# Last unit of the expert sum on token tile 1: the final expert split between TensorE and VectorE, with a new column order through the closing norm, gate, residual and store

A Trainium2 kernel in raw Bass, reviewed for correctness before it was run.

## The reference

~~~python
import jax
import jax.numpy as jnp
from jax import lax
import numpy as np
D_MODEL = 2048
BATCH = 1
SEQ = 256
DEPTH = 1
NSA_HEADS = 16
NSA_GROUPS = 4
NSA_HEADS_PER_GROUP = NSA_HEADS // NSA_GROUPS
NSA_HEAD_DIM = 64
NSA_ROPE_DIM = NSA_HEAD_DIM // 4
CMP_BLOCK = 32
CMP_STRIDE = 16
CMP_HIDDEN = 256
SEL_BLOCK = 64
SEL_TOPK = 16
WINDOW = 512
N_NSA_BRANCHES = 3
MLA_HEADS = 16
MLA_Q_RANK = 512
MLA_KV_RANK = 256
MLA_NOPE_DIM = 64
MLA_ROPE_DIM = 32
MLA_V_DIM = 64
PEER_HEADS = 8
PEER_N_KEYS = 128
PEER_N_EXPERTS = PEER_N_KEYS * PEER_N_KEYS
PEER_QUERY_DIM = 256
PEER_TOPK = 16
PEER_TOKEN_BLOCK = 128
N_BRANCHES = 2
ROPE_THETA = 500000.0
NORM_EPS = 1e-6
Q_BLOCK = 128
SEL_Q_BLOCK = 32
NEG_INF = -1e30
FORCE_BONUS = 1e4
IN_SIZES = (NSA_HEADS * NSA_HEAD_DIM,
            N_NSA_BRANCHES * 2 * NSA_GROUPS * NSA_HEAD_DIM,
            N_NSA_BRANCHES * NSA_HEADS,
            MLA_Q_RANK,
            MLA_KV_RANK,
            MLA_ROPE_DIM,
            N_BRANCHES * D_MODEL)
IN_COLS = sum(IN_SIZES)
kernel_name = 'hybrid_nsa_mla_peer_block'
def rms_norm(x, g):
    xf = x.astype(jnp.float32)
    y = xf * lax.rsqrt(jnp.mean(xf * xf, axis=-1, keepdims=True) + NORM_EPS)
    return (y * g.astype(jnp.float32)).astype(x.dtype)
def masked_softmax(s, mask):
    s = jnp.where(mask, s.astype(jnp.float32), NEG_INF)
    return jax.nn.softmax(s, axis=-1) * mask
def apply_rope(x, positions, rot_dim):
    half = rot_dim // 2
    inv_freq = ROPE_THETA ** (-jnp.arange(half, dtype=jnp.float32) * (2.0 / rot_dim))
    ang = positions.astype(jnp.float32)[:, :, None] * inv_freq
    cos = jnp.cos(ang)[:, :, None, :]
    sin = jnp.sin(ang)[:, :, None, :]
    xr = x[..., :rot_dim].astype(jnp.float32)
    x1, x2 = xr[..., :half], xr[..., half:]
    rot = jnp.concatenate([x1 * cos - x2 * sin, x2 * cos + x1 * sin], axis=-1)
    return jnp.concatenate([rot.astype(x.dtype), x[..., rot_dim:]], axis=-1)
def map_query_blocks(fn, seq_len, block):
    starts = jnp.arange(seq_len // block, dtype=jnp.int32) * block
    out = lax.map(fn, starts)
    def merge(a):
        a = jnp.moveaxis(a, 0, 1)
        return a.reshape((a.shape[0], seq_len) + a.shape[3:])
    return jax.tree_util.tree_map(merge, out)
def compress_blocks(kraw, pe, w1, b1, w2):
    B, T, G, d = kraw.shape
    n_cmp = (T - CMP_BLOCK) // CMP_STRIDE + 1
    idx = jnp.arange(n_cmp)[:, None] * CMP_STRIDE + jnp.arange(CMP_BLOCK)[None, :]
    blk = kraw[:, idx] + pe[:, None, :]
    blk = jnp.transpose(blk, (0, 1, 3, 2, 4)).reshape(B, n_cmp, G, CMP_BLOCK * d)
    return jax.nn.gelu(blk @ w1 + b1) @ w2
def nsa_attention(q_in, kv_in, gate_in, positions, cmp_pe, cmp_w1, cmp_b1, cmp_w2):
    B, T, _ = q_in.shape
    dt = q_in.dtype
    G, R, d = NSA_GROUPS, NSA_HEADS_PER_GROUP, NSA_HEAD_DIM
    scale = d ** -0.5
    q = apply_rope(q_in.reshape(B, T, NSA_HEADS, d), positions, NSA_ROPE_DIM).reshape(B, T, G, R, d)
    kv = kv_in.reshape(B, T, N_NSA_BRANCHES, 2, G, d)
    k_cmp = compress_blocks(apply_rope(kv[:, :, 0, 0], positions, NSA_ROPE_DIM),
                            cmp_pe[0], cmp_w1[0], cmp_b1[0], cmp_w2[0])
    v_cmp = compress_blocks(kv[:, :, 0, 1], cmp_pe[1], cmp_w1[1], cmp_b1[1], cmp_w2[1])
    k_sel = apply_rope(kv[:, :, 1, 0], positions, NSA_ROPE_DIM)
    v_sel = kv[:, :, 1, 1]
    k_win = apply_rope(kv[:, :, 2, 0], positions, NSA_ROPE_DIM)
    v_win = kv[:, :, 2, 1]
    n_cmp = k_cmp.shape[1]
    n_sel = T // SEL_BLOCK
    n_top = min(SEL_TOPK, n_sel)
    cmp_start = jnp.arange(n_cmp, dtype=jnp.int32) * CMP_STRIDE
    cmp_end = cmp_start + CMP_BLOCK - 1
    sel_start = jnp.arange(n_sel, dtype=jnp.int32) * SEL_BLOCK
    overlap = ((cmp_start[:, None] < sel_start[None, :] + SEL_BLOCK)
               & (cmp_end[:, None] >= sel_start[None, :])).astype(jnp.float32)
    blk_id = jnp.arange(n_sel, dtype=jnp.int32)
    k_blk = jnp.transpose(k_sel.reshape(B, n_sel, SEL_BLOCK, G, d), (0, 3, 1, 2, 4))
    v_blk = jnp.transpose(v_sel.reshape(B, n_sel, SEL_BLOCK, G, d), (0, 3, 1, 2, 4))
    b_ix = jnp.arange(B)[:, None, None, None]
    g_ix = jnp.arange(G)[None, None, :, None]
    in_blk = jnp.arange(SEL_BLOCK, dtype=jnp.int32)
    def cmp_sel_block(s):
        qb = lax.dynamic_slice_in_dim(q, s, SEL_Q_BLOCK, axis=1)
        t = s + jnp.arange(SEL_Q_BLOCK, dtype=jnp.int32)
        sc = jnp.einsum('bqgrd,bngd->bgrqn', qb, k_cmp) * scale
        p_cmp = masked_softmax(sc, cmp_end[None, :] <= t[:, None])
        o_cmp = jnp.einsum('bgrqn,bngd->bqgrd', p_cmp.astype(dt), v_cmp)
        imp = jnp.einsum('bgrqn,ns->bqgs', p_cmp, overlap)
        t_blk = t // SEL_BLOCK
        forced = ((blk_id[None, :] == 0) | (blk_id[None, :] == t_blk[:, None])
                  | (blk_id[None, :] == t_blk[:, None] - 1))
        valid = sel_start[None, :] <= t[:, None]
        imp = jnp.where(valid[None, :, None, :], imp + FORCE_BONUS * forced[None, :, None, :], NEG_INF)
        _, sel = lax.top_k(imp, n_top)
        kg = k_blk[b_ix, g_ix, sel]
        vg = v_blk[b_ix, g_ix, sel]
        tok = sel[..., None] * SEL_BLOCK + in_blk
        smask = (tok <= t[None, :, None, None, None]).reshape(B, SEL_Q_BLOCK, G, 1, n_top * SEL_BLOCK)
        ss = jnp.einsum('bqgrd,bqgkld->bqgrkl', qb, kg) * scale
        p_sel = masked_softmax(ss.reshape(B, SEL_Q_BLOCK, G, R, n_top * SEL_BLOCK), smask)
        o_sel = jnp.einsum('bqgrm,bqgmd->bqgrd', p_sel.astype(dt),
                           vg.reshape(B, SEL_Q_BLOCK, G, n_top * SEL_BLOCK, d))
        return o_cmp, o_sel
    k_pad = jnp.pad(k_win, ((0, 0), (WINDOW, 0), (0, 0), (0, 0)))
    v_pad = jnp.pad(v_win, ((0, 0), (WINDOW, 0), (0, 0), (0, 0)))
    def win_block(s):
        qb = lax.dynamic_slice_in_dim(q, s, Q_BLOCK, axis=1)
        kb = lax.dynamic_slice_in_dim(k_pad, s, WINDOW + Q_BLOCK, axis=1)
        vb = lax.dynamic_slice_in_dim(v_pad, s, WINDOW + Q_BLOCK, axis=1)
        t = s + jnp.arange(Q_BLOCK, dtype=jnp.int32)
        j = s - WINDOW + jnp.arange(WINDOW + Q_BLOCK, dtype=jnp.int32)
        band = (j[None, :] >= 0) & (j[None, :] <= t[:, None]) & (t[:, None] - j[None, :] < WINDOW)
        sc = jnp.einsum('bqgrd,bkgd->bqgrk', qb, kb) * scale
        p = masked_softmax(sc, band[None, :, None, None, :])
        return jnp.einsum('bqgrk,bkgd->bqgrd', p.astype(dt), vb)
    o_cmp, o_sel = map_query_blocks(cmp_sel_block, T, SEL_Q_BLOCK)
    o_win = map_query_blocks(win_block, T, Q_BLOCK)
    g = jax.nn.sigmoid(gate_in.astype(jnp.float32)).astype(dt).reshape(B, T, G, R, N_NSA_BRANCHES)
    o = g[..., 0:1] * o_cmp + g[..., 1:2] * o_sel + g[..., 2:3] * o_win
    return o.reshape(B, T, NSA_HEADS * d)
def mla_attention(c_q, c_kv, k_r, positions, q_norm_g, w_q_up, kv_norm_g, w_kv_up):
    B, T, _ = c_q.shape
    dt = c_q.dtype
    H = MLA_HEADS
    scale = (MLA_NOPE_DIM + MLA_ROPE_DIM) ** -0.5
    q = (rms_norm(c_q, q_norm_g) @ w_q_up).reshape(B, T, H, MLA_NOPE_DIM + MLA_ROPE_DIM)
    q_nope = q[..., :MLA_NOPE_DIM]
    q_rope = apply_rope(q[..., MLA_NOPE_DIM:], positions, MLA_ROPE_DIM)
    kv = (rms_norm(c_kv, kv_norm_g) @ w_kv_up).reshape(B, T, H, MLA_NOPE_DIM + MLA_V_DIM)
    k_nope = kv[..., :MLA_NOPE_DIM]
    v = kv[..., MLA_NOPE_DIM:]
    k_rope = apply_rope(k_r[:, :, None, :], positions, MLA_ROPE_DIM)[:, :, 0]
    key_pos = jnp.arange(T, dtype=jnp.int32)
    def mla_block(s):
        qn = lax.dynamic_slice_in_dim(q_nope, s, Q_BLOCK, axis=1)
        qr = lax.dynamic_slice_in_dim(q_rope, s, Q_BLOCK, axis=1)
        t = s + jnp.arange(Q_BLOCK, dtype=jnp.int32)
        sc = (jnp.einsum('bqhd,bkhd->bhqk', qn, k_nope)
              + jnp.einsum('bqhd,bkd->bhqk', qr, k_rope)) * scale
        p = masked_softmax(sc, (key_pos[None, :] <= t[:, None])[None, None])
        return jnp.einsum('bhqk,bkhd->bqhd', p.astype(dt), v)
    o = map_query_blocks(mla_block, T, Q_BLOCK)
    return o.reshape(B, T, H * MLA_V_DIM)
def token_mixer(h, positions, w_in, cmp_pe, cmp_w1, cmp_b1, cmp_w2, mla_q_norm_g, mla_w_q_up,
                mla_kv_norm_g, mla_w_kv_up, w_branch_nsa, w_branch_mla, w_out):
    B, T, _ = h.shape
    dt = h.dtype
    proj = h @ w_in
    parts = []
    off = 0
    for n in IN_SIZES:
        parts.append(proj[..., off:off + n])
        off += n
    q_nsa, kv_nsa, g_nsa, c_q, c_kv, k_r, g_merge = parts
    o_nsa = nsa_attention(q_nsa, kv_nsa, g_nsa, positions, cmp_pe, cmp_w1, cmp_b1, cmp_w2)
    o_mla = mla_attention(c_q, c_kv, k_r, positions, mla_q_norm_g, mla_w_q_up, mla_kv_norm_g, mla_w_kv_up)
    gates = jax.nn.sigmoid(g_merge.astype(jnp.float32)).astype(dt).reshape(B, T, N_BRANCHES, D_MODEL)
    merged = gates[:, :, 0] * (o_nsa @ w_branch_nsa) + gates[:, :, 1] * (o_mla @ w_branch_mla)
    return merged @ w_out
def peer_ffn(h, w_q, sub_keys, u, v):
    B, T, D = h.shape
    dt = h.dtype
    half = PEER_QUERY_DIM // 2
    qry = (h @ w_q).reshape(B, T, PEER_HEADS, 2, half)
    s = jnp.einsum('bthpd,hpnd->bthpn', qry, sub_keys).astype(jnp.float32)
    s1, i1 = lax.top_k(s[:, :, :, 0], PEER_TOPK)
    s2, i2 = lax.top_k(s[:, :, :, 1], PEER_TOPK)
    n_cand = PEER_TOPK * PEER_TOPK
    cand_s = (s1[..., :, None] + s2[..., None, :]).reshape(B, T, PEER_HEADS, n_cand)
    cand_i = (i1[..., :, None] * PEER_N_KEYS + i2[..., None, :]).reshape(B, T, PEER_HEADS, n_cand)
    top_s, pos = lax.top_k(cand_s, PEER_TOPK)
    expert = jnp.take_along_axis(cand_i, pos, axis=-1)
    gate = jax.nn.softmax(top_s, axis=-1).astype(dt)
    n_tok = B * T
    n_pick = PEER_HEADS * PEER_TOPK
    hf = h.reshape(n_tok, D)
    ef = expert.reshape(n_tok, n_pick)
    gf = gate.reshape(n_tok, n_pick)
    def expert_block(s0):
        hs = lax.dynamic_slice_in_dim(hf, s0, PEER_TOKEN_BLOCK, 0)
        es = lax.dynamic_slice_in_dim(ef, s0, PEER_TOKEN_BLOCK, 0)
        gs = lax.dynamic_slice_in_dim(gf, s0, PEER_TOKEN_BLOCK, 0)
        act = jax.nn.gelu(jnp.einsum('cd,ced->ce', hs, u[es]))
        return jnp.einsum('ce,ced->cd', gs * act, v[es])
    starts = jnp.arange(n_tok // PEER_TOKEN_BLOCK, dtype=jnp.int32) * PEER_TOKEN_BLOCK
    y = lax.map(expert_block, starts)
    return y.reshape(B, T, D)
def setup_inputs(seed: int = 0) -> dict:
    key = jax.random.key(seed)
    ks = jax.random.split(key, 26)
    L, D = DEPTH, D_MODEL
    def nrm(k, shape, scale):
        return jax.random.normal(k, shape, jnp.float32) * scale
    def gain(k, shape):
        return 1.0 + 0.01 * jax.random.normal(k, shape, jnp.float32)
    offset = jax.random.randint(ks[2], (BATCH, 1), 0, 1024, dtype=jnp.int32)
    nsa_w = NSA_HEADS * NSA_HEAD_DIM
    mla_w = MLA_HEADS * MLA_V_DIM
    return {
        'x': nrm(ks[0], (BATCH, SEQ, D), 1.0),
        'c': nrm(ks[1], (BATCH, D), 1.0),
        'positions': offset + jnp.arange(SEQ, dtype=jnp.int32)[None, :],
        'ada_w': nrm(ks[3], (L, D, 6 * D), 0.5 * D ** -0.5),
        'ada_b': nrm(ks[4], (L, 6 * D), 0.02),
        'attn_pre_g': gain(ks[5], (L, D)),
        'attn_post_g': gain(ks[6], (L, D)),
        'w_in': nrm(ks[7], (L, D, IN_COLS), D ** -0.5),
        'cmp_pe': nrm(ks[8], (L, 2, CMP_BLOCK, NSA_HEAD_DIM), 0.1),
        'cmp_w1': nrm(ks[9], (L, 2, CMP_BLOCK * NSA_HEAD_DIM, CMP_HIDDEN), (CMP_BLOCK * NSA_HEAD_DIM) ** -0.5),
        'cmp_b1': nrm(ks[10], (L, 2, CMP_HIDDEN), 0.02),
        'cmp_w2': nrm(ks[11], (L, 2, CMP_HIDDEN, NSA_HEAD_DIM), CMP_HIDDEN ** -0.5),
        'mla_q_norm_g': gain(ks[12], (L, MLA_Q_RANK)),
        'mla_w_q_up': nrm(ks[13], (L, MLA_Q_RANK, MLA_HEADS * (MLA_NOPE_DIM + MLA_ROPE_DIM)), MLA_Q_RANK ** -0.5),
        'mla_kv_norm_g': gain(ks[14], (L, MLA_KV_RANK)),
        'mla_w_kv_up': nrm(ks[15], (L, MLA_KV_RANK, MLA_HEADS * (MLA_NOPE_DIM + MLA_V_DIM)), MLA_KV_RANK ** -0.5),
        'w_branch_nsa': nrm(ks[16], (L, nsa_w, D), nsa_w ** -0.5),
        'w_branch_mla': nrm(ks[17], (L, mla_w, D), mla_w ** -0.5),
        'w_out': nrm(ks[18], (L, D, D), D ** -0.5),
        'ffn_pre_g': gain(ks[19], (L, D)),
        'ffn_post_g': gain(ks[20], (L, D)),
        'peer_w_q': nrm(ks[21], (L, D, PEER_HEADS * PEER_QUERY_DIM), D ** -0.5),
        'peer_sub_keys': nrm(ks[22], (L, PEER_HEADS, 2, PEER_N_KEYS, PEER_QUERY_DIM // 2), (PEER_QUERY_DIM // 2) ** -0.5),
        'peer_u': nrm(ks[23], (L, PEER_N_EXPERTS, D), D ** -0.5),
        'peer_v': nrm(ks[24], (L, PEER_N_EXPERTS, D), D ** -0.5),
    }
def reference(x, c, positions, ada_w, ada_b, attn_pre_g, attn_post_g, w_in, cmp_pe, cmp_w1, cmp_b1,
              cmp_w2, mla_q_norm_g, mla_w_q_up, mla_kv_norm_g, mla_w_kv_up, w_branch_nsa, w_branch_mla,
              w_out, ffn_pre_g, ffn_post_g, peer_w_q, peer_sub_keys, peer_u, peer_v):
    for l in range(DEPTH):
        mod = jax.nn.silu(c) @ ada_w[l] + ada_b[l]
        sh_a, sc_a, g_a, sh_f, sc_f, g_f = [m[:, None, :] for m in jnp.split(mod, 6, axis=-1)]
        h = rms_norm(x, attn_pre_g[l]) * (1 + sc_a) + sh_a
        y = token_mixer(h, positions, w_in[l], cmp_pe[l], cmp_w1[l], cmp_b1[l], cmp_w2[l],
                        mla_q_norm_g[l], mla_w_q_up[l], mla_kv_norm_g[l], mla_w_kv_up[l],
                        w_branch_nsa[l], w_branch_mla[l], w_out[l])
        x = x + g_a * rms_norm(y, attn_post_g[l])
        h = rms_norm(x, ffn_pre_g[l]) * (1 + sc_f) + sh_f
        y = peer_ffn(h, peer_w_q[l], peer_sub_keys[l], peer_u[l], peer_v[l])
        x = x + g_f * rms_norm(y, ffn_post_g[l])
    return x
_drawn_inputs = setup_inputs
def setup_inputs(seed=0):
    import zlib
    import numpy as np
    out = dict(_drawn_inputs(seed))
    spreads = {}
    factors = {'attn_pre_g': 3.453,
     'attn_post_g': 3.31,
     'cmp_b1': 2.934,
     'mla_q_norm_g': 6.545,
     'mla_kv_norm_g': 4.095,
     'ffn_post_g': 8.0}
    for name, (base, spread) in spreads.items():
        noise = np.random.default_rng([zlib.crc32(name.encode()), seed]).standard_normal(out[name].shape)
        drawn = base * np.exp(spread * noise) if base else spread * noise
        out[name] = jnp.asarray(drawn.astype(out[name].dtype))
    for name, factor in factors.items():
        out[name] = (out[name] * factor).astype(out[name].dtype)
    return out
~~~

## The kernel before

This version passed the check below.

Parts that the change does not touch are left out, as marked.

~~~python
from contextlib import ExitStack
import numpy as np
import concourse.bass as bass
from concourse import mybir
ALU = mybir.AluOpType
ACT = mybir.ActivationFunctionType
AX_X = mybir.AxisListType.X
F32 = mybir.dt.float32
F32R = mybir.dt.float32r
I32 = mybir.dt.int32
U32 = mybir.dt.uint32
P = 128
D = 2048
SEQ = 256
NT = SEQ // P
KD = D // P
NC = 512
HEADS, GROUPS, HD = 16, 4, 64
RPG = HEADS // GROUPS
PAIRS = HEADS // 2
NROPE, MROPE = 16, 32
CB, CS, CH = 32, 16, 256
NCMP = (SEQ - CB) // CS + 1
MQ, MKV, MN = 512, 256, 64
MD = MN + MROPE
# ... lines 26 to 32 left out
EPS = 1e-6
NEG = -1e30
NSA_SCALE = HD ** -0.5
MLA_SCALE = MD ** -0.5
PH, NK, TOPK = 8, 128, 16
RING = 8
RING0 = 5
BATCH = 4
WSLOTS = 8
W2SLOTS = 4
ADA_SLOTS = 4
NSEG = 6
TWO_PI = 2.0 * np.pi
PI_PARTS = (6.28125, 0.0019340515136718750, 1.2556659146e-06)
MAGIC = 12582912.0
PI_CLAMP = 3.1415925
class Chain:
    def __init__(self, eng, sem):
        self.eng, self.sem, self.n, self.i, self.step = eng, sem, 0, None, 0
    def did(self, ins):
        ins.then_inc(self.sem, 1)
        self.n += 1
# ... lines 55 to 65 left out
def build(nc, x, c, positions, ada_w, ada_b, attn_pre_g, attn_post_g, w_in, cmp_pe, cmp_w1, cmp_b1, cmp_w2,
          mla_q_norm_g, mla_w_q_up, mla_kv_norm_g, mla_w_kv_up, w_branch_nsa, w_branch_mla, w_out,
          ffn_pre_g, ffn_post_g, peer_w_q, peer_sub_keys, peer_u, peer_v, out):
    mod_dram = nc.dram_tensor("mod_rows", [4, D], F32).ap()
# ... lines 70 to 79 left out
    with ExitStack() as ctx:
        def sem(name):
            return ctx.enter_context(nc.semaphore(name))
        KW = 256
        AR, WR, PR, GR, ER, FR, ACCR, IR, SR, TR = 16, 32, 27, 32, 32, 32, 8, 8, 6, 4
        total = AR + WR + PR + GR + ER + FR + ACCR + IR + SR + TR
        arena_at = -(-nc.sbuf_base // 32) * 32
        arena = ctx.enter_context(nc.sbuf_tensor("arena", [P, total * KW], F32))
# ... lines 88 to 158 left out
        X = [at(o_g, D), at(o_g + 16 * KW, D)]
# ... lines 160 to 190 left out
        def sb(name, shape, dt=F32):
            return ctx.enter_context(nc.sbuf_tensor(name, shape, dt))
# ... lines 193 to 238 left out
        PS = ctx.enter_context(nc.psum_tensor("PS", [P, 8, 512], F32))
# ... lines 240 to 285 left out
        sst_ready, top_ready, gexp_ready, idx_ready, idx_taken = (sem("sst_ready"), sem("top_ready"), sem("gexp_ready"),
                                                                  sem("idx_ready"), sem("idx_taken"))
        u_in = [sem(f"u_in{i}") for i in range(RING)]
        v_in = [sem(f"v_in{i}") for i in range(RING)]
        u0_free, v0_free = sem("u0_free"), sem("v0_free")
        u_free, v_free = sem("u_free"), sem("v_free")
        gelu_ready, coef_ready, diag_ready, y_ready = sem("gelu_ready"), sem("coef_ready"), sem("diag_ready"), sem("y_ready")
        y_scaled, sq_done = sem("y_scaled"), sem("sq_done")
        out_ready, out_stored = sem("out_ready"), sem("out_stored")
        MAIN = (2, 3, 4, 0, 1, 5)
        QTRS = D // NC
        STEPS = tuple((k, 2) for k in range(0, KD, 2))
        PARTS = 4
        MOD_BANK, ADA_NSA = (3, 5, 5, 0), 2 * KD - 8
        WIDE45, WIDE23, TAILS = range(3)
        FIRST = []
        for q, (k0, s) in enumerate(STEPS):
            early = s if q == len(STEPS) - 1 else s // 2
            FIRST += [(q, WIDE45, k0 + k) for k in range(s)] + [(q, WIDE23, k0 + k) for k in range(early)]
            FIRST += [(q, TAILS, k0 + k) for k in range(0, s, 2)] + [(q, WIDE23, k0 + k) for k in range(early, s)]
        FIRST_TILES = len(FIRST)
        def first_done(q, kind):
            return max(m + 1 for m, f in enumerate(FIRST) if f[0] == q and f[1] == kind)
        CH_QUP, CH_KVUP, CH_GATE = HEADS * MD // NC, HEADS * 2 * MN // NC, 8
        TAIL0 = len(MAIN) * NC
        TAIL = GM0 - TAIL0
        W_C3, W_C4, W_CMP, W_G0 = 40, 48, 56, 64
        W_QUP = W_G0 + 6 * 8
        W_KVUP = W_QUP + CH_QUP * 2
        W_G5 = W_KVUP + CH_KVUP
        W_BR = W_G5 + 2 * 8
        GATES = (0, 6, 1, 2, 3, 4, 5, 7)
        MIX = 3 * 4 * 8
        def w2_landed(i):
            return 16 * (len(range(i % W2SLOTS, W_BR + MIX, WSLOTS)) + i // W2SLOTS + 1)
        def gate_tile(c_):
            return W_G0 + 8 * c_ if c_ < 6 else W_G5 + 8 * (c_ - 6)
        TB_H = 8
        TURN_AT, SK_AT = (20, 22, 36, 38), (40, 42, 44, 46)
        Q_AT = ((73, 82, MIX, MIX + 2), (82, 88, MIX, MIX + 2))
        SC_AT = ((74, 85, MIX + 1, MIX + 3), (85, 91, MIX + 1, MIX + 3))
        QUERIES, NARROW = 64, 16
        GATE_F_AT = (40, 44)
        LAST_OUT = 4
        LAST_PE, LAST_DVE = tuple(range(TOPK - 3)) + (TOPK - 1,), (TOPK - 3, TOPK - 2)
        POOL_GATED = 3
        NSA_UNITS = PAIRS * 2
        UNITS = NSA_UNITS + PAIRS
        OUTS = GROUPS + PAIRS
        LAG = 4
        SLOTS = PH * TOPK + LAG
        FIRST1 = 5
        MIX1 = FIRST1 + 2 * UNITS + 8
        def unit_slot(n):
            return FIRST1 + (2 * n if n <= NSA_UNITS else 2 * n + 4)
        def head_slot(p, hh):
            return unit_slot(NSA_UNITS + p) - 2 + hh if p else FIRST1 + hh
        NORM = MIX1 + 63 // 2
        H2_SLOT = NORM + 7
        def mix_slot(i):
            if i < 64:
                return MIX1 + i // 2
            return H2_SLOT + 1 + (i - 64) // 2 if i < MIX else H2_SLOT + 17 + i - MIX
        TOPK_AT, GEXP_AT = (1, 4, 7, 10), 8
        ROW0 = 2 * KD
# ... lines 351 to 354 left out
        ADA_FIRST = [(q, j, 4 * 2 // s) for q, (k0, s) in enumerate(STEPS) for j in range(0, KD, 4 * 2 // s)]
        TURNS = [(q, t) for t in range(NT) for q in range(QTRS)]
# ... lines 357 to 367 left out
        def _(sp):
# ... lines 369 to 374 left out
            def load_chunk(m, c0, cols=NC):
                for k in range(8):
                    load(m + k, win_v[:, 2 * k:2 * k + 2, c0:c0 + cols], cols)
            for m, (q, kind, k) in enumerate(FIRST):
                sp.wait_ge(ada_used, 1 + m * 4 // 5)
                if kind == TAILS:
# ... lines 381 to 402 left out
            def mix_src(i):
                stage, half, k = i // 32, i // 16 % 2, i % 16
                cols = slice(half * 2 * NC, (half + 1) * 2 * NC)
                if stage == 0:
                    return (wn_v if k < 8 else wm_v)[:, k % 8, cols]
# ... lines 408 to 410 left out
            for i in range(MIX):
# ... lines 412 to 419 left out
                if i == 7:
                    sp.wait_ge(ada_cols, len(STEPS) + 4)
                    sp.wait_ge(mod_stored, 16)
                    mod_row(gate_a_row[0], 0, row_in[0])
# ... lines 424 to 427 left out
                if i == 23:
                    mod_row(shift_f_row, 1, shift_in)
                    sp.wait_ge(weighed, UNITS)
                    sp.dma_start(shift_k[0:4, :, :], mod_dram[1, :].rearrange("(a b d) -> b a d", a=4, b=4)).then_inc(shift_in, 16)
                if i == 39:
                    sp.wait_ge(merged_ready, 4)
                    sp.dma_start(X[0], x_v[:, 0, :]).then_inc(x2_in[0], 16)
            sp.wait_ge(weighed, 2 * UNITS)
            sp.dma_start(mod_rows[0:16, :], mod_dram[0:4, :].rearrange("k (n c) -> (k n) c", n=4)).then_inc(row_in[1], 16)
            for i in range(MIX):
                if i >= W2SLOTS:
                    sp.wait_ge(w2_used, i - W2SLOTS + 1)
                sp.dma_start(wide2[:, i % W2SLOTS, :], mix_src(i)).then_inc(w_landed[i % W2SLOTS], 16)
                if i == 39:
                    sp.wait_ge(merged_ready, 8)
                    sp.dma_start(X[1], x_v[:, 1, :]).then_inc(x2_in[1], 16)
            sp.wait_ge(out_ready, 1)
            sp.dma_start(out_v[:, 0, :], X[0]).then_inc(out_stored, 16)
            for k in range(D // NC):
                cols = slice(k * NC, (k + 1) * NC)
                sp.wait_ge(out_ready, k + 2)
                sp.dma_start(out_v[:, 1, cols], X[1][:, cols]).then_inc(out_stored, 16)
            sp.wait_ge(out_stored, 16 * (1 + D // NC))
        @block.gpsimd
        def _(pool):
            ch = Chain(pool, pool_done)
            def ada_first(n):
                if n >= ADA_SLOTS:
                    pool.wait_ge(ada_used, n - ADA_SLOTS + 1)
                q, j, rows_ = ADA_FIRST[n]
                k0, s = STEPS[q]
                place = ada_ring[:, n % ADA_SLOTS, :].rearrange("p (j s n) -> p j s n", j=rows_, s=2)
                for seg in range(2):
                    c0 = seg * D + k0 * P
                    pool.dma_start(place[:, :, seg, :], ada_v[:, j:j + rows_, c0:c0 + s * P]).then_inc(
                        ada_in[n % ADA_SLOTS], 16)
            def ada_row(r):
                seg, j = 2 + r // KD, r % KD
                if r == ADA_NSA + 2:
# ... lines 467 to 532 left out
            for odd in range(2):
                half = slice(HD * odd, HD * odd + HD)
                ch.wait()
                for b in range(2):
                    ch.did(pool.memset(kz[half, b, :, 1 - odd, :], 0.0))
                    ch.did(pool.tensor_copy(kz[half, b, :, odd, :], kT[half, b, :, 0:P]))
            for j in range(4):
                rows32, odd = slice(32 * j, 32 * j + 32), j % 2
                ch.wait()
                ins = pool.tensor_copy(vcz[rows32, :, j // 2, HD * odd:HD * odd + HD], vc[rows32, :, :])
                ch.did(ins) if j < 3 else ins.then_inc(vkeep_ready, 1)
            for r in range(KD + 8, 4 * KD):
                ada_row(r)
# ... lines 546 to 569 left out
            def v_row0(i):
                if i >= RING0:
                    pool.wait_ge(v0_free, i - RING0 + 1)
                else:
                    pool.wait_ge(w_used, W_BR + MIX - 6 + 2 * min(i, 3))
                fetch(v_tab, Vrow0[i % RING0], i // TOPK % 2, i % TOPK, v_in[i % RING0])
            for i in range(PH * TOPK):
                if i >= RING0:
                    v_row0(i - RING0)
                u_row0(i)
            def batch(r, now, b, tab, first):
                ring, free, landed = (Urow, u_free, u_in) if tab is u_tab else (Vrow, v_free, v_in)
                if not first or b >= 2:
                    pool.wait_ge(free, r * TOPK + ((b + 1) * BATCH - RING))
                pool.sem_inc(pool_passed, 1)
                for e in range(b * BATCH, (b + 1) * BATCH):
                    if first and 3 <= e < RING:
                        pool.wait_ge(u0_free if tab is u_tab else v0_free, PH * TOPK - RING + e + 1)
                    fetch(tab, ring[e % RING], now, e, landed[slot_sem[e % RING]])
                    if first and tab is u_tab and e < RING0:
                        v_row0(PH * TOPK - RING0 + e)
            ORDER = ((u_tab, 0), (u_tab, 1), (v_tab, 0), (u_tab, 2), (v_tab, 1), (u_tab, 3), (v_tab, 2), (v_tab, 3))
            LAST_ORDER = ORDER[:5] + ((v_tab, 2), (u_tab, 3), (v_tab, 3))
            def unit(r, now, first=False, last=False):
                take(r + PH, now)
                if first:
                    pool.wait_ge(w2_used, MIX)
                    pool.wait_ge(sc_in, 8)
                for tab, b in LAST_ORDER if last else ORDER:
                    batch(r, now, b, tab, first)
            unit(0, 0, first=True)
            with pool.Fori(0, PH // 2 - 1) as i:
                for k in range(2):
                    unit(i * 2 + 1 + k, 1 - k)
            unit(PH - 1, 1, last=True)
            pool.wait_ge(row_out, 4)
            for k in range(POOL_GATED):
                cols = slice(k * NC, (k + 1) * NC)
                pool.wait_ge(y_sum, k + 1)
                pool.tensor_tensor(Urow[2][:, cols], Urow[0][:, cols], gate_f_row[:, cols], ALU.mult).then_inc(y_scaled, 1)
        @block.scalar
        def _(act):
            with nc.allow_non_contiguous_dma("a few hundred words"):
                act.dma_start(ccol[:, :], c.rearrange("o (p j) -> (o p) j", p=P)).then_inc(c_in, 16)
            with nc.allow_non_contiguous_dma("a few hundred words"):
                act.dma_start(pos_i[:, :], positions.rearrange("o (t p) -> p (o t)", p=P)).then_inc(small_in, 16)
            act.dma_start(cmp_rows[0:32, :], cmp_pe.rearrange("l s (i e) d -> (l s i) (e d)", e=2)).then_inc(small_in, 16)
            act.dma_start(cmp_rows[32:32 + 2 * KD, :], ada_b[0, 0:2 * D].rearrange("(k n) -> k n", n=P)).then_inc(small_in, 16)
            act.dma_start(cmp_rows[32 + 2 * KD:32 + 3 * KD, :],
                          attn_pre_g.rearrange("l (k n) -> (l k) n", n=P)).then_inc(small_in, 16)
            act.wait_ge(c_in, 16)
            nc.scalar.activation(csil[:, :], ccol[:, :], ACT.Silu).then_inc(silu_ready, 1)
            def root(n, col, cnt):
                act.wait_ge(msq_ready, n)
                nc.scalar.activation(rstd[:, col:col + cnt], msq[:, col:col + cnt], ACT.Sqrt).then_inc(root_ready, 1)
            act.wait_ge(x_in, 16 * NT)
            act.wait_ge(idx_taken, 1)
            act.wait_ge(rows_set, 3)
            for t in range(NT):
                ins = nc.scalar.activation(x_tok[:, t, :], X0[:, t, :], ACT.Square, scale=float(D) ** -0.5,
                                           accum_out=msq[:, RMS_X + t:RMS_X + t + 1])
            ins.then_inc(msq_ready, 1)
# ... lines 632 to 635 left out
            for t in range(NT):
                nc.scalar.activation(x_tok[:, t, :], X0[:, t, :], ACT.Copy, scale=rstd[:, t:t + 1]).then_inc(xn_ready, 1)
            for n, (q, t) in enumerate(TURNS):
                act.wait_ge(tr_done, n + 1)
                nc.scalar.copy(hT[:, 4 * q:4 * q + 4, t * P:(t + 1) * P],
                               PS[:, n, :].rearrange("p (a b) -> p a b", b=P)).then_inc(tr_out, 1)
            act.wait_ge(tr_done, len(TURNS) + 1)
            nc.scalar.copy(mod_const.rearrange("p a b -> p (a b)"), PS[:, 7, 32:32 + 3 * KD])
            nc.scalar.copy(cmp_cols[:, :], PS[:, 7, 0:32]).then_inc(cmpcols_ready, 1)
# ... lines 645 to 661 left out
            def part_copy(q, kind):
                act.wait_ge(w_used, first_done(q, kind))
                cols = slice(0, NC) if kind == WIDE45 else slice(NC, NC + TAIL)
                for t in range(NT):
                    dst = partial[(q - 1) % PARTS][:, t, cols] if q else proj[:, t, G0 + cols.start:G0 + cols.stop]
                    ins = nc.scalar.copy(dst, PS[:, 6 + t, 0:cols.stop - cols.start])
                ins.then_inc(part_out, 1)
            for q in range(len(STEPS)):
                part_copy(q, WIDE45)
                if q == len(STEPS) - 1:
                    for n in range(3):
                        main_out(n, first_done(q, WIDE23))
# ... lines 674 to 719 left out
            act.wait_ge(cexp_in, 1)
            nc.scalar.activation(csc, csc, ACT.Exp, scale=NSA_SCALE).then_inc(cexp_ready, 1)
            act.wait_ge(lat_ready, 1)
            chunk_out(7, gate_tile(1) + 8, lambda t: gates_v[:, t, GATES[1] * NC:(GATES[1] + 1) * NC], pj_out, 0)
# ... lines 724 to 897 left out
            def second_projections(s):
                for half in range(2):
                    if s == mix_slot(4 * half):
                        gate_row_out(half, gate_a_row[1], half + 1)
                    if s == mix_slot(GATE_F_AT[half]):
                        gate_row_out(half, gate_f_row, half + 3)
                for n in range(4):
                    if s == mix_slot(TURN_AT[n]):
# ... lines 906 to 916 left out
                if s == NORM + 3:
                    act.wait_ge(x1_ready[1], 1)
                    nc.scalar.activation(h2[1], X[1], ACT.Square, scale=float(D) ** -0.5,
                                         accum_out=msq[:, RMS_X1:RMS_X1 + 1]).then_inc(norm_in, 1)
                if s == NORM + 5:
# ... lines 922 to 925 left out
            def diags(cols):
                for e in cols:
                    nc.scalar.activation(diag[e % 8], ident[:, :], ACT.Copy, scale=coef[:, e:e + 1]).then_inc(diag_ready, 1)
            for s in range(SLOTS):
                u, b = s // TOPK, s // BATCH
# ... lines 931 to 941 left out
                    diags(range((b - 1) % 4 * BATCH, (b - 1) % 4 * BATCH + BATCH))
                if s < MIX1:
                    second_attention(s)
                second_projections(s)
                if s % TOPK == GEXP_AT and u < PH:
                    gate_exp(u + 1)
                if s % BATCH == BATCH - 1 and u < PH:
                    cols = slice(b % 4 * BATCH, b % 4 * BATCH + BATCH)
                    act.wait_ge(u0_free, (b + 1) * BATCH)
                    nc.scalar.activation(act_g[:, cols], dots[:, cols], ACT.Gelu_apprx_tanh).then_inc(gelu_ready, 1)
            def e_squares(t):
                if t == 0:
                    act.wait_ge(v0_free, PH * TOPK)
                for k in range(D // NC):
                    if t:
                        act.wait_ge(y_sum, k + 1)
                    if 4 * t + k:
                        act.wait_ge(sq_done, 4 * t + k)
                    nc.scalar.activation(sq_junk, Urow[0][:, k * NC:(k + 1) * NC] if t else PS[:, k, :], ACT.Square, scale=float(D) ** -0.5,
                                         accum_out=ysq[:, t, k:k + 1]).then_inc(sq_done, 1)
                act.wait_ge(sq_done, 4 * t + 4)
                act.sem_inc(y_ready, 1)
            def unit(r, first=False, last=False):
                if not last:
                    act.wait_ge(idx_ready, r + (PH + 1))
                    if first:
                        act.wait_ge(sc_out, 8)
                    fetch(scores[1][:, 1, :] if first else scores[1][:, bass.ds(r + 1, 1), :].rearrange("p a n -> p (a n)"))
                for b in range(TOPK // BATCH):
                    cols = slice(b * BATCH, (b + 1) * BATCH)
                    act.wait_ge(u_free, r * TOPK + (b + 1) * BATCH)
                    nc.scalar.activation(act_g[:, cols], dots[:, cols], ACT.Gelu_apprx_tanh).then_inc(gelu_ready, 1)
                    if b == 2 and not last:
                        gate_exp(r + (PH + 1))
                    if first and b < 2:
                        act.wait_ge(v0_free, PH * TOPK - RING + (b + 1) * BATCH)
                    else:
                        act.wait_ge(v_free, r * TOPK + ((b + 1) * BATCH - RING))
                    act.wait_ge(coef_ready, r * 4 + (PH * 4 + b + 1))
                    diags([e for e in range(b * BATCH, (b + 1) * BATCH) if not last or e in LAST_PE])
                    if first and b == 1:
                        e_squares(0)
# ... lines 984 to 986 left out
            with act.Fori(0, PH - 2) as r:
                unit(r + 1)
            unit(PH - 1, last=True)
            nc.scalar.activation(msq[:, 15:16], eps[:, :], ACT.Sqrt)
            e_squares(1)
            root(8, RMS_F + 1, 1)
        @block.tensor
        def _(pe):
# ... lines 995 to 1017 left out
            pe.wait_ge(pool_done, 5)
            for n, (q, t) in enumerate(TURNS):
                pe.wait_ge(xn_ready, t + 1)
                for k in range(4):
                    ins = nc.tensor.transpose(PS[:, n, k * P:(k + 1) * P], x_tok[:, t, (4 * q + k) * P:(4 * q + k + 1) * P],
                                              ident[:, :])
                ins.then_inc(tr_done, 1)
            pe.wait_ge(tr_out, len(TURNS))
            pe.wait_ge(small_in, 16 * 4)
            rows_n = 32 + 3 * KD
# ... lines 1028 to 1066 left out
            pe.wait_ge(pj_out, 3)
            pe.wait_ge(part_out, 2 * len(STEPS))
            for b in range(4):
                for k in range(4):
# ... lines 1071 to 1450 left out
            def v_row0(i):
                pe.wait_ge(v_in[i % RING0], 16 * (i // RING0 + 1))
                pe.wait_ge(diag_ready, i + 1)
                for k in range(4):
# ... lines 1455 to 1486 left out
                            pe.wait_ge(row_out, 4)
                        mix(1, i)
                if s == NORM + 4:
                    pe.wait_ge(y_mul, 8)
                    ffn_row(2)
                if s == NORM + 6:
                    pe.wait_ge(row_out, 5)
                    ffn_row(1)
                if s == H2_SLOT:
                    pe.wait_ge(h2_ready[1], 1)
                    for g in range(4):
                        turn_h2(g)
                if s >= LAG:
                    v_row0(s - LAG)
            def unit(r, first=False, last=False):
                for n, e in enumerate(LAST_PE if last else range(TOPK)):
                    pe.wait_ge(v_in[slot_sem[e % RING]], r * 32 + (sem_base[e % RING] + 16 * (e // RING + 1)))
                    pe.wait_ge(diag_ready, r * TOPK + (PH * TOPK + n + 1))
                    for k in range(4):
                        ins = nc.tensor.matmul(PS[:, 4 + k, :], diag[e % 8], Vrow[e % RING][:, k * NC:(k + 1) * NC],
                                               start=(first and e == 0), stop=False, skip_group_check=True)
                        if last and e == LAST_PE[-1] and k < 3:
                            ins.then_inc(v_free, 1)
                    ins.then_inc(v_free, 1)
            pe.wait_ge(q_nat, 8)
            pe.wait_ge(sc_out, 8)
            unit(0, first=True)
            with pe.Fori(0, PH - 2) as r:
                unit(r + 1)
            unit(PH - 1, last=True)
        @block.vector
        def _(dve):
            v = nc.vector
            ch = Chain(dve, dve_done)
            link = ch.link
            v.memset(mod_gain, 1.0).then_inc(rows_set, 1)
            v.memset(mod_bias, 0.0).then_inc(rows_set, 1)
            v.memset(rstd[:, 0:1], 0.0).then_inc(idx_taken, 1)
            def mean_square(col, src, junk):
                return v.tensor_tensor_reduce(junk, src, src, 1.0 / src.shape[-1], EPS, ALU.mult, ALU.add,
                                              msq[:, col:col + 1])
            def inverse_root(n, col, cnt):
# ... lines 1529 to 1535 left out
            def modulate(q):
                if q == 0:
                    dve.wait_ge(cmpcols_ready, 1)
                    dve.wait_ge(tr_out, len(TURNS))
                k0, s = STEPS[q]
                cols, c0 = slice(k0, k0 + s), 2 * k0
                dve.wait_ge(ada_cols, q + 1)
                ch.did(v.tensor_tensor(mod_cols[:, 0, cols], PS[:, 6, c0:c0 + s], mod_const[:, 0, cols], ALU.add))
                link(v.tensor_tensor(mod_cols[:, 1, cols], PS[:, 6, c0 + s:c0 + 2 * s], mod_const[:, 1, cols], ALU.add))
                link(v.scalar_tensor_tensor(out=mod_cols[:, 1, cols], in0=mod_cols[:, 1, cols], scalar=1.0,
# ... lines 1546 to 1549 left out
            def add_part(q):
                dve.wait_ge(part_out, 2 * q + 2)
                link(v.tensor_tensor(proj[:, :, G0:GM0], proj[:, :, G0:GM0], partial[(q - 1) % PARTS], ALU.add))
            for n, (q, j0, rows_) in enumerate(ADA_FIRST):
                part, wid = first_acc(q), 2 * STEPS[q][1] * P
                rows_ahead = 0 if q == 1 else 1 if q >= PARTS else rows_
# ... lines 1556 to 1558 left out
                for k in range(rows_):
# ... lines 1560 to 1567 left out
                    else:
                        ins = v.tensor_scalar(part, w, csil[:, j:j + 1], None, ALU.mult)
                    ch.did(ins) if k < rows_ - 1 else ins.then_inc(ada_used, 1)
                    if q and j0 == 0 and k + 1 == rows_ahead:
                        modulate(q - 1)
                if n == 0:
                    x_scales()
                if q >= PARTS and j0 == 0:
                    add_part(q - PARTS + 1)
            modulate(len(STEPS) - 1)
            def reduced(r, k):
                link(v.tensor_scalar(ang[:, 2, :], ang[:, k, :], 1.0 / TWO_PI, None, ALU.mult))
# ... lines 1580 to 1599 left out
            def ada_row(r):
# ... lines 1601 to 1608 left out
                else:
                    dve.wait_ge(ada_cols, len(STEPS) + seg - 2)
                    ins = v.tensor_scalar(acc, w, csil[:, 0:1], None, ALU.mult)
                ins.then_inc(ada_used, 1)
# ... lines 1613 to 1627 left out
            def mod_out(k):
                dve.wait_ge(modrow_in, 16 * 7)
                dve.wait_ge(ada_cols, len(STEPS) + k + 1)
                if k:
                    dve.wait_ge(mod_stored, 16 * k)
# ... lines 1633 to 1861 left out
            def h2_part(g):
                cols = slice(g * NC, (g + 1) * NC)
                v.scalar_tensor_tensor(out=h2[0][:, cols], in0=ys[:, cols], scalar=stat[:, 6:7], in1=h2[0][:, cols],
                                       op0=ALU.mult, op1=ALU.add).then_inc(h2b_ready, 1)
# ... lines 1866 to 1887 left out
            def top16(row, values, work):
                ch.did(v.max(top[:, row, 0:8], values))
                settled()
                v.max_index(topi[:, row, 0:8], top[:, row, 0:8], values)
                ch.did(v.match_replace(work, top[:, row, 0:8], values, -3e38))
                settled()
                ch.did(v.max(top[:, row, 8:16], work))
                settled()
                ch.did(v.max_index(topi[:, row, 8:16], top[:, row, 8:16], work))
                settled()
            def topk_parts(u):
# ... lines 1899 to 1910 left out
                def experts():
                    ch.did(v.tensor_scalar(ab_u[:, 0, :], topi[:, 2, :], 4, None, ALU.logical_shift_right))
                    ch.did(v.tensor_scalar(ab_u[:, 1, :], topi[:, 2, :], TOPK - 1, None, ALU.bitwise_and))
                    link(v.tensor_copy(topf[:, :, :], topi[:, 0:2, :]))
                    link(v.tensor_copy(ab_f[:, :, :], ab_u[:, :, :]))
                    link(v.tensor_tensor(onehot, ab_f[:, :, :].unsqueeze(3).to_broadcast([P, 2, TOPK, TOPK]),
                                         iota_f[:, :].unsqueeze(1).unsqueeze(1).to_broadcast([P, 2, TOPK, TOPK]),
                                         ALU.is_equal))
                    link(v.tensor_tensor(onehot, onehot, topf[:, :, :].unsqueeze(2).to_broadcast([P, 2, TOPK, TOPK]),
                                         ALU.mult))
                    link(v.tensor_reduce(i12[:, :, :], onehot, AX_X, ALU.add))
                    v.scalar_tensor_tensor(out=idx_next[:, :], in0=i12[:, 0, :], scalar=float(NK), in1=i12[:, 1, :],
                                           op0=ALU.mult, op1=ALU.add).then_inc(idx_ready, 1)
                    dve.wait_ge(gexp_ready, u + 1)
                    link(v.reciprocal(gate_s[:, 2:3], gate_s[:, 1:2]))
                    link(v.tensor_scalar(gate_next[:, :], gate_e[:, :], gate_s[:, 2:3], None, ALU.mult))
                return [lambda: halves(0), lambda: halves(1), candidates, experts]
            TOPK_STEPS = 22
            def coefs(u, b):
                cols = slice(b * BATCH, (b + 1) * BATCH)
                dve.wait_ge(gelu_ready, u * 4 + (b + 1))
                v.tensor_tensor(coef[:, cols], act_g[:, cols], gate_now[:, cols], ALU.mult).then_inc(coef_ready, 1)
            def finish(t):
                dve.wait_ge(row_out, 4)
                if t:
                    for k in range(D // NC):
                        cols = slice(k * NC, (k + 1) * NC)
                        dve.wait_ge(v_free, (PH - 1) * TOPK + len(LAST_PE) + k)
                        v.tensor_tensor(Urow[0][:, cols], PS[:, 4 + k, :], Urow[1][:, cols], ALU.add).then_inc(y_sum, 1)
                    dve.wait_ge(y_sum, D // NC)
                    ch.did(v.tensor_tensor(Urow[2][:, POOL_GATED * NC:], Urow[0][:, POOL_GATED * NC:],
                                           gate_f_row[:, POOL_GATED * NC:], ALU.mult))
                dve.wait_ge(y_ready, t + 1)
                link(v.tensor_reduce(msq[:, RMS_F + t:RMS_F + t + 1], ysq[:, t, :], AX_X, ALU.add))
                v.tensor_scalar(msq[:, RMS_F + t:RMS_F + t + 1], msq[:, RMS_F + t:RMS_F + t + 1], EPS, None,
                                ALU.add).then_inc(msq_ready, 1)
                inverse_root(7 + t, RMS_F + t, 1)
                if t:
                    for k in range(D // NC):
                        cols = slice(k * NC, (k + 1) * NC)
                        if k < POOL_GATED:
                            dve.wait_ge(y_scaled, k + 1)
                        v.scalar_tensor_tensor(out=X[1][:, cols], in0=Urow[2][:, cols], scalar=rstd[:, RMS_F + 1:RMS_F + 2],
                                               in1=X[1][:, cols], op0=ALU.mult, op1=ALU.add).then_inc(out_ready, 1)
                    return
                yt = PS[:, 4 * t:4 * t + 4, :].rearrange("p a b -> p (a b)")
                link(v.scalar_tensor_tensor(out=yt, in0=yt, scalar=rstd[:, RMS_F + t:RMS_F + t + 1], in1=gate_f_row,
                                            op0=ALU.mult, op1=ALU.mult))
                v.tensor_tensor(X[t], X[t], yt, ALU.add).then_inc(out_ready, 1)
            for part in topk_parts(0):
                part()
            def second_attention(s):
                for n in range(UNITS):
                    if s == unit_slot(n) + 1:
                        mask_max(1, n)
                    if s == unit_slot(n) + 2:
                        normalise(1, n)
            def second_projections(s):
                for n in range(4):
                    if s == mix_slot(8 * n + 7):
# ... lines 1971 to 1995 left out
            def coefs(u, b):
                cols = slice(b * BATCH, (b + 1) * BATCH)
                dve.wait_ge(gelu_ready, u * 4 + (b + 1))
                v.tensor_tensor(coef[:, cols], act_g[:, cols], gate_now[:, cols], ALU.mult).then_inc(coef_ready, 1)
            def dot0(i):
                dve.wait_ge(u_in[i % RING0], 16 * (i // RING0 + 1))
# ... lines 2002 to 2021 left out
            def batch(r, b):
                for e in range(b * BATCH, (b + 1) * BATCH):
                    dve.wait_ge(u_in[slot_sem[e % RING]], r * 32 + (sem_base[e % RING] + 16 * (e // RING + 1)))
                    row = Urow[e % RING]
                    v.tensor_tensor_reduce(row, row, h2[1], 1.0, 0.0, ALU.mult, ALU.add,
                                           dots[:, e:e + 1]).then_inc(u_free, 1)
            def unit(r, first=False, last=False):
                if first:
                    dve.wait_ge(coef_ready, PH * 4)
                link(v.tensor_copy(gate_now[:, :], gate_next[:, :]))
                parts = [] if last else topk_parts(r + (PH + 1))
                for b in range(TOPK // BATCH):
                    batch(r, b)
                    if parts:
                        parts[b]()
                    coefs(r + PH, b)
                    if first and b == 2:
                        finish(0)
                dve.wait_ge(coef_ready, (r + PH) * 4 + 4)
                if last:
                    for e in LAST_DVE:
                        dve.wait_ge(v_in[slot_sem[e % RING]], r * 32 + (sem_base[e % RING] + 16 * (e // RING + 1)))
                        if e == LAST_DVE[0]:
                            link(v.tensor_scalar(Urow[1], Vrow[e % RING], coef[:, e:e + 1], None, ALU.mult))
                        else:
                            link(v.scalar_tensor_tensor(out=Urow[1], in0=Vrow[e % RING], scalar=coef[:, e:e + 1], in1=Urow[1],
                                                        op0=ALU.mult, op1=ALU.add))
            unit(0, first=True)
            with dve.Fori(0, PH - 2) as r:
                ch.enter(r, TOPK_STEPS + 1)
                unit(r + 1)
                ch.leave(PH - 2)
            unit(PH - 1, last=True)
            finish(1)
_INS = ["x", "c", "positions", "ada_w", "ada_b", "attn_pre_g", "attn_post_g", "w_in", "cmp_pe", "cmp_w1", "cmp_b1",
        "cmp_w2", "mla_q_norm_g", "mla_w_q_up", "mla_kv_norm_g", "mla_w_kv_up", "w_branch_nsa", "w_branch_mla", "w_out",
        "ffn_pre_g", "ffn_post_g", "peer_w_q", "peer_sub_keys", "peer_u", "peer_v"]
def kernel(**inputs):
    import numpy as _np
    import concourse.bacc as _bacc
    from concourse import mybir as _mybir
    from concourse.bass_utils import run_bass_kernel_spmd as _run
    nc = _bacc.Bacc("TRN2", target_bir_lowering=False, num_devices=1)
    arrays, args = {}, []
    for name in _INS:
        a = _np.ascontiguousarray(inputs[name])
        arrays[f"in_{name}_dram"] = a
        args.append(nc.dram_tensor(f"in_{name}_dram", a.shape, _mybir.dt.from_np(a.dtype), kind="ExternalInput").ap())
    out = nc.dram_tensor("out_0_dram", (1, SEQ, D), _mybir.dt.float32, kind="ExternalOutput").ap()
# ... lines 2071 to 2074 left out
~~~

## The change

The tail of the kernel waits on the last gathered expert row and on the four matmuls that add it into PSUM. This version lets TensorE add that row into only two of the four banks. VectorE folds the other two banks into its partial sum beforehand and finishes those columns with one fused multiply-add straight from the gathered row. All later consumers then walk the columns in the order 2, 3, 0, 1, so the columns that do not need the last matmuls go first.

~~~diff
--- before.py
+++ after.py
@@ -328,8 +328,10 @@
         GATE_F_AT = (40, 44)
         LAST_OUT = 4
         LAST_PE, LAST_DVE = tuple(range(TOPK - 3)) + (TOPK - 1,), (TOPK - 3, TOPK - 2)
         POOL_GATED = 3
+        LAST_BANKS = 2
+        LAST_COLS = (2, 3, 0, 1)
         NSA_UNITS = PAIRS * 2
         UNITS = NSA_UNITS + PAIRS
         OUTS = GROUPS + PAIRS
         LAG = 4
@@ -442,11 +444,11 @@
                     sp.wait_ge(merged_ready, 8)
                     sp.dma_start(X[1], x_v[:, 1, :]).then_inc(x2_in[1], 16)
             sp.wait_ge(out_ready, 1)
             sp.dma_start(out_v[:, 0, :], X[0]).then_inc(out_stored, 16)
-            for k in range(D // NC):
+            for n, k in enumerate(LAST_COLS):
                 cols = slice(k * NC, (k + 1) * NC)
-                sp.wait_ge(out_ready, k + 2)
+                sp.wait_ge(out_ready, n + 2)
                 sp.dma_start(out_v[:, 1, cols], X[1][:, cols]).then_inc(out_stored, 16)
             sp.wait_ge(out_stored, 16 * (1 + D // NC))
         @block.gpsimd
         def _(pool):
@@ -602,11 +604,11 @@
                 for k in range(2):
                     unit(i * 2 + 1 + k, 1 - k)
             unit(PH - 1, 1, last=True)
             pool.wait_ge(row_out, 4)
-            for k in range(POOL_GATED):
+            for n, k in enumerate(LAST_COLS[:POOL_GATED]):
                 cols = slice(k * NC, (k + 1) * NC)
-                pool.wait_ge(y_sum, k + 1)
+                pool.wait_ge(y_sum, n + 1)
                 pool.tensor_tensor(Urow[2][:, cols], Urow[0][:, cols], gate_f_row[:, cols], ALU.mult).then_inc(y_scaled, 1)
         @block.scalar
         def _(act):
             with nc.allow_non_contiguous_dma("a few hundred words"):
@@ -956,9 +958,10 @@
                     if t:
                         act.wait_ge(y_sum, k + 1)
                     if 4 * t + k:
                         act.wait_ge(sq_done, 4 * t + k)
-                    nc.scalar.activation(sq_junk, Urow[0][:, k * NC:(k + 1) * NC] if t else PS[:, k, :], ACT.Square, scale=float(D) ** -0.5,
+                    c0 = LAST_COLS[k] * NC
+                    nc.scalar.activation(sq_junk, Urow[0][:, c0:c0 + NC] if t else PS[:, k, :], ACT.Square, scale=float(D) ** -0.5,
                                          accum_out=ysq[:, t, k:k + 1]).then_inc(sq_done, 1)
                 act.wait_ge(sq_done, 4 * t + 4)
                 act.sem_inc(y_ready, 1)
             def unit(r, first=False, last=False):
@@ -1501,14 +1504,16 @@
             def unit(r, first=False, last=False):
                 for n, e in enumerate(LAST_PE if last else range(TOPK)):
                     pe.wait_ge(v_in[slot_sem[e % RING]], r * 32 + (sem_base[e % RING] + 16 * (e // RING + 1)))
                     pe.wait_ge(diag_ready, r * TOPK + (PH * TOPK + n + 1))
-                    for k in range(4):
+                    banks = LAST_BANKS if last and e == LAST_PE[-1] else 4
+                    for k in range(banks):
                         ins = nc.tensor.matmul(PS[:, 4 + k, :], diag[e % 8], Vrow[e % RING][:, k * NC:(k + 1) * NC],
                                                start=(first and e == 0), stop=False, skip_group_check=True)
-                        if last and e == LAST_PE[-1] and k < 3:
+                        if banks < 4:
                             ins.then_inc(v_free, 1)
-                    ins.then_inc(v_free, 1)
+                    if banks == 4:
+                        ins.then_inc(v_free, 1)
             pe.wait_ge(q_nat, 8)
             pe.wait_ge(sc_out, 8)
             unit(0, first=True)
             with pe.Fori(0, PH - 2) as r:
@@ -1932,25 +1937,32 @@
                 v.tensor_tensor(coef[:, cols], act_g[:, cols], gate_now[:, cols], ALU.mult).then_inc(coef_ready, 1)
             def finish(t):
                 dve.wait_ge(row_out, 4)
                 if t:
-                    for k in range(D // NC):
+                    for n, k in enumerate(LAST_COLS):
                         cols = slice(k * NC, (k + 1) * NC)
-                        dve.wait_ge(v_free, (PH - 1) * TOPK + len(LAST_PE) + k)
-                        v.tensor_tensor(Urow[0][:, cols], PS[:, 4 + k, :], Urow[1][:, cols], ALU.add).then_inc(y_sum, 1)
+                        if k < LAST_BANKS:
+                            dve.wait_ge(v_free, (PH - 1) * TOPK + len(LAST_PE) + k)
+                            ins = v.tensor_tensor(Urow[0][:, cols], PS[:, 4 + k, :], Urow[1][:, cols], ALU.add)
+                        else:
+                            ins = v.scalar_tensor_tensor(out=Urow[0][:, cols], in0=Vrow[LAST_PE[-1] % RING][:, cols],
+                                                         scalar=coef[:, LAST_PE[-1]:LAST_PE[-1] + 1], in1=Urow[1][:, cols],
+                                                         op0=ALU.mult, op1=ALU.add)
+                        ins.then_inc(y_sum, 1)
                     dve.wait_ge(y_sum, D // NC)
-                    ch.did(v.tensor_tensor(Urow[2][:, POOL_GATED * NC:], Urow[0][:, POOL_GATED * NC:],
-                                           gate_f_row[:, POOL_GATED * NC:], ALU.mult))
+                    for k in LAST_COLS[POOL_GATED:]:
+                        cols = slice(k * NC, (k + 1) * NC)
+                        ch.did(v.tensor_tensor(Urow[2][:, cols], Urow[0][:, cols], gate_f_row[:, cols], ALU.mult))
                 dve.wait_ge(y_ready, t + 1)
                 link(v.tensor_reduce(msq[:, RMS_F + t:RMS_F + t + 1], ysq[:, t, :], AX_X, ALU.add))
                 v.tensor_scalar(msq[:, RMS_F + t:RMS_F + t + 1], msq[:, RMS_F + t:RMS_F + t + 1], EPS, None,
                                 ALU.add).then_inc(msq_ready, 1)
                 inverse_root(7 + t, RMS_F + t, 1)
                 if t:
-                    for k in range(D // NC):
+                    for n, k in enumerate(LAST_COLS):
                         cols = slice(k * NC, (k + 1) * NC)
-                        if k < POOL_GATED:
-                            dve.wait_ge(y_scaled, k + 1)
+                        if n < POOL_GATED:
+                            dve.wait_ge(y_scaled, n + 1)
                         v.scalar_tensor_tensor(out=X[1][:, cols], in0=Urow[2][:, cols], scalar=rstd[:, RMS_F + 1:RMS_F + 2],
                                                in1=X[1][:, cols], op0=ALU.mult, op1=ALU.add).then_inc(out_ready, 1)
                     return
                 yt = PS[:, 4 * t:4 * t + 4, :].rearrange("p a b -> p (a b)")
@@ -2042,11 +2054,17 @@
                     for e in LAST_DVE:
                         dve.wait_ge(v_in[slot_sem[e % RING]], r * 32 + (sem_base[e % RING] + 16 * (e // RING + 1)))
                         if e == LAST_DVE[0]:
                             link(v.tensor_scalar(Urow[1], Vrow[e % RING], coef[:, e:e + 1], None, ALU.mult))
+                            dve.wait_ge(v_free, (PH - 1) * TOPK + len(LAST_PE) - 1)
+                            late = slice(LAST_BANKS * NC, D)
+                            link(v.tensor_tensor(Urow[1][:, late], Urow[1][:, late],
+                                                 PS[:, 4 + LAST_BANKS:8, :].rearrange("p a b -> p (a b)"), ALU.add))
                         else:
                             link(v.scalar_tensor_tensor(out=Urow[1], in0=Vrow[e % RING], scalar=coef[:, e:e + 1], in1=Urow[1],
                                                         op0=ALU.mult, op1=ALU.add))
+                    e = LAST_PE[-1]
+                    dve.wait_ge(v_in[slot_sem[e % RING]], r * 32 + (sem_base[e % RING] + 16 * (e // RING + 1)))
             unit(0, first=True)
             with dve.Fori(0, PH - 2) as r:
                 ch.enter(r, TOPK_STEPS + 1)
                 unit(r + 1)
~~~

## The check

The check is the build for the chip, then a run in the instruction-level simulator with its race detector on. The run must end, and the outputs must be finite and agree with the reference within bounds. The ways it can end:

A. it passes
B. a data race: two accesses to the same memory (SBUF, PSUM or DRAM) that nothing orders, a PSUM bank conflict among them
C. a semaphore race: a wait that different increments can meet, or an increment or clear that is not ordered with a wait and can change what the wait sees
D. deadlock or hang: instructions wait on each other for ever, whether the build finds the cycle, the simulator stops, or the run times out
E. NaN or inf turns up in an output or on the way
F. wrong values: finite, but they differ from the reference by more than the check allows
G. a read of memory that was never written or still holds another tile's data, or an access out of bounds
H. the build refuses the kernel: no space, an operand or instruction that the hardware rules do not allow, or a check of the builder such as low-precision accumulation
I. the chip stops the program with an error

## The review, before the run

The constants give `LAST_PE = (0..12, 15)`, `LAST_DVE = (13, 14)`, `LAST_BANKS = 2` and `LAST_COLS = (2, 3, 0, 1)`. The last unit is r = 7, entered with `v_free` at 7·16 = 112.

**`v_free` counts.**
- Experts 0 to 12 take `banks == 4` and add one each, on the bank-7 matmul, reaching 125.
- Expert 15 takes `banks = 2` and adds one per matmul, giving 126 and 127.
- The new wait `(PH - 1) * TOPK + len(LAST_PE) - 1` is 125, so banks 6 and 7 hold experts 0 to 12 of this unit and everything earlier.
- The waits in `finish` are 126 + k, now only for k = 0 and 1. Nothing shown still needs 128 or 129.
- GpSimd and ScalarE wait for at most 112 + 8 = 120 in this unit.
- Earlier units and the PE loop have `last=False`, so they still add 16 each.

**PSUM.** The new VectorE read covers `PS[:, 6:8, :]`. The only matmuls that can still run then are expert 15's, into banks 4 and 5. Bank 4 is read at 126 while bank 5 may be written, which the earlier version already did. The Trainium skill's PSUM page puts collisions at bank and quadrant, so these accesses are disjoint. Every group was already read with `stop=False`. The new add has one PSUM operand, and both sides are [128, 1024].

**`Urow[1]`.** The `tensor_scalar` for expert 13, the add of the late half and the multiply-add for expert 14 are each wrapped in `link`. Its body is not shown. Its use on dependent in-place operations elsewhere implies increment then wait, which orders these same-engine read-after-writes. The loop's `TOPK_STEPS + 1` chain count is untouched, because the extra link is outside the loop.

**The sum.** Columns 0 and 1 are PSUM (0 to 12 and 15) plus `Urow[1]` (13 and 14). Columns 2 and 3 are `Urow[1]` (13, PSUM 0 to 12, 14) plus `Vrow[7] * coef[:, 15]`. Each expert enters once.

**`Vrow[7]` and `coef`.** This is the place that deserves the least trust, since VectorE is a new reader of that slot.
- The wait added at the end of `unit` uses PE's own expression with e = 15 and r = 7, so it covers the second fetch into slot 7 in that unit.
- No later gather is issued. `sq_junk` was already written by `e_squares(0)` while the ring was live, so it should not alias the row.
- `coef[:, 15]` is covered by `dve.wait_ge(coef_ready, (r + PH) * 4 + 4)`.

**Column order.**
- `y_sum` rises for columns 2, 3, 0, 1.
- GpSimd waits `n + 1` and gates columns 2, 3, 0.
- ScalarE waits `k + 1` and squares `LAST_COLS[k]`. Its accumulator slots are only summed, so their order does not matter, and `t == 0` still reads `PS[:, k, :]`.
- VectorE gates column 1 after `y_sum` reaches 4, and the following `link` waits on it.
- The final loop waits `y_scaled` 1 to 3 for columns 2, 3, 0, and column 1 is its own.
- SP waits `out_ready` 2 to 5 in the same order. The single `out_ready` from `finish(0)` comes first.

**Writes to `Urow[0]` and `Urow[2]`.** Their last ring users are the dot products of experts 8 and 10. These are ordered through `u_free`, the gelu and `coef_ready` before the tail. GpSimd and VectorE write disjoint columns of `Urow[2]`.

**Deadlock.** VectorE's wait for 125 needs the diagonals and rows of experts 0 to 12. By then VectorE has issued every dot product and coefficient. GpSimd's last V batch needs only `v_free` 120. No cycle forms.

**Operand rules and numerics.** The fused operation has the same form as the existing one on expert 14. All operands start at partition 0. The order of addition changes, and for columns 2 and 3 expert 15's product moves from TensorE to VectorE.

Chances: A 93%, B 2%, C 1%, D 1%, E 0.5%, F 1.5%, G 0.5%, H 0.4%, I 0.1%.

Forecast: A.

## The result

The version passed the check. It also gave the right result on a Trainium2 chip.

## Which parts matter

Each of these was run through the same check:

- the change without its part at lines 446 to 608 (from `for k in range(D // NC):`) of the kernel before: failed with a data race ("RaceCondition: Single-core race (core 0) / READ(arena) without proper synchronization with prior op WRITE(arena) which is DVE instruction #1920, but this READ is only synchronized with DVE instructions through #1918. / Prior Instruction I-10478 : DVE TensorTensor wait:S[v_free]>=126 out=[dt.float32@arena_set+12288:[[50432, 128], [1, 512]]] in=[dt.float32@PS_set+2048:[[4096, 128], [1, 512]], dt.float32@arena_set+14336:[[50432, 128], [1, 512]]] op=AluOpType.add  update:S[y_sum]++1")
- the change without its part at lines 1505 to 1942 (from `for k in range(4):`) of the kernel before: failed with a data race ("PsumBankConflict: PSUM bank conflict (core 0): PE WRITE(PS) and the earlier DVE READ(PS) both use PSUM bank 6, partitions 0-31, and nothing orders them: the earlier instruction is DVE instruction #1916 and engine PE is only synchronized with DVE instructions through #1914. Two engines may not access one 2048-byte PSUM bank within the same 32-partition quadrant at the same time, reads included and whether or not their bytes overlap (here partitions 0-127 on DVE and 0-127 on PE): the bank is one single-ported RAM per partition and the hardware does not arb")
- the change without its part at lines 2046 to 2049 (from `else:`) of the kernel before: failed with a data race ("RaceCondition: Single-core race (core 0) / READ(arena) without proper synchronization with prior op WRITE(arena) that updates v_in2 to 672, but this READ only waited on v_in2 >= 656. The prior op is SDMA packets on SWDGE queue 0 (qPoolDynamic) engines 0,1,2,3,4,5,6,7,8,9,10,11,12,13,14,15 (#639 on engine 0). / Prior Instruction I-2639 :  PL DMACopy out=[dt.float32@arena_set+10240:[[50432, 128], [1, 2048]]] in=[dt.float32@in_peer_v_dram_set:[[2048, 16384], [1, 2048]], dt.uint32@idx_now_set+31:[[32, 128], [1, 1]], R[Pool_last_index_2637]] queue=qPoolDynami")

## Why

The check ended clean, and three runs with a part left out each failed. Those three runs decide the riskiest places.

**Banks 6 and 7.** VectorE adds `PS[:, 4 + LAST_BANKS:8, :]` into the late half of `Urow[1]` after `dve.wait_ge(v_free, (PH - 1) * TOPK + len(LAST_PE) - 1)`.
- That value is 112 + 14 − 1 = 125. `v_free` enters the last unit at 7·16 = 112 and experts 0 to 12 add one each, on their bank-7 matmul.
- Expert 15 is still to come on TensorE, and no wait holds it back until this read is done. It is safe only because `banks = LAST_BANKS if last and e == LAST_PE[-1] else 4` keeps it in banks 4 and 5.
- The run without the part at lines 1505 to 1942 restored four banks, and with them the old column loop in `finish`. It reported a TensorE write to bank 6 against VectorE instruction #1916, with TensorE synchronised only through #1914.
- Counting VectorE's code, the last coefficient product is #1914, the expert-13 multiply #1915 and the bank add #1916. The numbers agree.

**The gathered row of expert 15.** VectorE now reads `Vrow[7]` itself, where before only TensorE did.
- The added `dve.wait_ge(v_in[slot_sem[e % RING]], ...)` with e = 15 orders it behind the gather.
- The run without lines 2046 to 2049 reported a read that had waited only for `v_in2 >= 656` where the gather takes it to 672. The gather's index offset, `idx_now_set+31`, is 1·16 + 15, so it is expert 15 from index half 1, the half that the last unit uses.
- The same expression gives 16 less for expert 7, the previous user of that slot. The wait VectorE already performs for expert 14 concerns another slot and does not cover this one.

**Column order.** `y_sum` counts finished columns without naming them, so every consumer that acts on a partial count must walk `LAST_COLS`.
- VectorE's order makes column 2 #1918, column 3 #1919 and column 0 #1920.
- The run without lines 446 to 608 left SP and GpSimd in the old order. GpSimd's first `y_sum` wait then covers only #1918 while it reads column 0. The tool named the write waiting on `S[v_free]>=126`, instruction #1920, with the read synchronised through #1918.
- SP's `out_ready` wait depends on the order in the same way. That half was not isolated.

**PSUM columns 0 and 1.** Expert 15's two matmuls raise `v_free` to 126 and 127, and `finish` waits for 126 + k with k = 0 and 1. No shown wait needs more than 127. A wait left at 128 would never be met (not run).

**The sum.** Counting the last unit's experts (PSUM also holds the earlier units), columns 0 and 1 are PSUM (experts 0 to 12 and 15) plus `Urow[1]` (13 and 14). Columns 2 and 3 fold PSUM (0 to 12) into `Urow[1]` and add expert 15 from its row. Each expert enters once.

**Not settled.** The left-out parts are groups of lines. The third removed the bank add together with the row wait, so the value the add supplies was not tested alone. A wait one lower than 125, and the ScalarE part in `e_squares` left in the old order, were not run. The bodies of `link`, `settled` and the `sq_junk` definition are not printed. That they order in-place VectorE operations and keep clear of `Vrow[7]` rests on the clean pass.

## On a chip

The version also gave the right result on a Trainium2 chip; how many runs that covers is not shown. The Trainium skill's VectorE page records same-engine reads after writes coming back stale on silicon when no semaphore stands between, so the chained `Urow[1]` updates rest on `link`, whose body is not printed.

## The review in hindsight

The forecast of A was right. The deciding steps were the `v_free` count (125 after expert 12, then 126 and 127) and the statement that "The only matmuls that can still run then are expert 15's, into banks 4 and 5". The second left-out run failed in bank 6 as soon as TensorE was given four banks again.

The place named as deserving the least trust, "VectorE is a new reader of that slot", is where the third run broke, on the `v_in` wait the review had worked out. The column-order walk matches the first run, where GpSimd in the old order read a column whose write it had not waited for.

One step was weaker than the rest. The review argued that `sq_junk` "should not alias the row" from its earlier use while the ring was live. That is an inference, since the definition is not printed, though the clean pass is consistent with it.

## What to carry to other kernels

When work moves from one engine to another, give the new reader a wait that covers the data's producer: here the added wait gives VectorE the gather's full semaphore count, which TensorE's own wait did not. When a counting semaphore stands for "the next piece is done", a changed order must reach every consumer that acts on a partial count, because the count does not say which piece. When, as here with matmuls under `skip_group_check=True`, one engine reads a PSUM bank before another has finished its group, check that a wait covers the writes the read depends on, and that each remaining write goes to another bank or quadrant or waits for the read.
